# A change to a kernel

A Trainium2 kernel in Tile. Each change is traced through the code before it is run; then its result is given, and at the end why.

## The inputs

From the reference program:

~~~python
D_MODEL = 1024
BATCH = 1
SEQ = 512
DEPTH = 4
CHUNK = 64
QBLOCK = 128
ROPE_THETA = 10000.0
NORM_EPS = 1e-6
N_MIXERS = 3
A_HEADS = 8
A_QK_DIM = 64
A_V_DIM = 2 * A_QK_DIM
A_WIDTH = A_HEADS * A_V_DIM
A_QK_WIDTH = A_HEADS * 2 * A_QK_DIM
A_IN = 2 * A_QK_WIDTH + A_WIDTH + A_WIDTH
B_WIDTH = D_MODEL
B_CONV = 31
B_IN = 3 * B_WIDTH
C_HEADS = 8
C_NOPE = 128
C_ROPE = 64
C_QK = C_NOPE + C_ROPE
C_V = 128
C_Q_LORA = 256
C_KV_LORA = 128
C_WIDTH = C_HEADS * C_V
C_IN = C_Q_LORA + C_KV_LORA + C_ROPE + C_WIDTH
N_A = (DEPTH + 2) // 3
N_B = (DEPTH + 1) // 3
N_C = DEPTH // 3
DEPTH_2 = 2
GRID_W = 64
CTX_LEN = 256
N_EVEN = (DEPTH_2 + 1) // 2
N_ODD = DEPTH_2 // 2
EPS = 1e-6
CHUNK_2 = 128
D_A = D_MODEL
A_GROUPS = 8
A_GROUP_DIM = D_A // A_GROUPS
D_B = D_MODEL
HYENA_ORDER = 2
SHORT_CONV = 3
FILTER_EMB = 33
FILTER_BANDS = (FILTER_EMB - 1) // 2
FILTER_HIDDEN = 64
DECAY_TARGET = 1e-2
FAST_DECAY_PCT = 0.3
SLOW_DECAY_PCT = 1.5
HEAD_DIM = 128
N_HEADS = D_MODEL // HEAD_DIM
def setup_inputs(seed=0):
    out = dict(first_inputs(seed))
    for name, value in second_inputs(seed + 1).items():
        if name != "x":
            out[name + "_2"] = value
    return out
def setup_inputs(seed=0):
    import zlib
    import numpy as np
    out = dict(_drawn_inputs(seed))
    spreads = {}
    factors = {'b_b_in': 3.141,
     'b_conv_b': 2.937,
     'b_ln_b': 4.838,
     'c_norm_g': 4.516,
     'c_cq_norm_g': 7.579,
     'c_ckv_norm_g': 4.888,
     'c_q_norm_g': 6.356,
     'c_k_norm_g': 6.575,
     'gmlp_ln_g_2': 3.204,
     'gmlp_ln_b_2': 3.15,
     'gmlp_b_s_2': 193.39}
    for name, (base, spread) in spreads.items():
        noise = np.random.default_rng([zlib.crc32(name.encode()), seed]).standard_normal(out[name].shape)
        drawn = base * np.exp(spread * noise) if base else spread * noise
        out[name] = __import__('jax').numpy.asarray(drawn.astype(out[name].dtype))
    for name, factor in factors.items():
        out[name] = (out[name] * factor).astype(out[name].dtype)
    return out
~~~

## The kernel

This version passes the check below. Parts that the changes do not touch are left out, as marked.

~~~python
import math
from contextlib import ExitStack
from itertools import chain
import numpy as np
import concourse.bass as bass
import concourse.tile as tile
from concourse import mybir
from concourse.masks import make_identity
F32 = mybir.dt.float32
F32R = mybir.dt.float32r
BF16 = mybir.dt.bfloat16
AF = mybir.ActivationFunctionType
ALU = mybir.AluOpType
AX = mybir.AxisListType
PSUM = bass.MemoryType.PSUM
DRAM = bass.MemoryType.DRAM
P = 128
EPS = 1e-6
def f(ap):
    return ap.bitcast(F32)
class Ctx:
    pass
def setup(es, tc, A, index):
    k = Ctx()
    k.tc, k.nc, k.A, k.index = tc, tc.nc, A, index
    nc = tc.nc
    k.const = es.enter_context(tc.tile_pool(name="const", bufs=1))
    k.dram = es.enter_context(tc.tile_pool(name="dram", bufs=1, space=DRAM))
    k.psp = es.enter_context(tc.tile_pool(name="psp", bufs=1, space=PSUM))
    k.ident = k.const.tile([P, P], F32, name="ident")
    make_identity(nc, k.ident)
# ... lines 32 to 59 left out
def ps(k, tag, bufs=1, pool=None):
    return (pool or k.lps).tile([P, 512], F32, tag=tag, name=tag, bufs=bufs)
def mmps(k):
    return k.psp.tile([P, 512], F32, tag="mm", name="mm", bufs=2)
def tps(k):
    return k.psp.tile([P, 512], F32, tag="tp", name="tp", bufs=1)
def s2(k, w=512, dt=F32):
    return k.tmp.tile([P, w], dt, tag="s2", name="s2", bufs=k.s2_bufs)
def st(k, w=8, tag="st"):
    return k.st.tile([P, w], F32, tag=tag, name=tag, bufs=16)
# ... lines 70 to 72 left out
def split(k, H, L, src, act=True):
    nc = k.nc
    if act:
        nc.scalar.activation(out=H, in_=src, func=AF.Copy)
    else:
        nc.vector.tensor_copy(out=H, in_=src)
    nc.vector.tensor_tensor(out=L, in0=src, in1=f(H), op=ALU.subtract)
def wload(k, ap, n, nk, raws=None):
    nc = k.nc
    per = max(1, 1024 // n)
    out = []
    for k0 in range(0, nk, per):
        kk = min(per, nk - k0)
        if raws:
            raw = raws[k0 // per]
        else:
            raw = k.raw.tile([P, kk * n], F32, tag="raw", name="raw", bufs=k.raw_bufs)
            nc.sync.dma_start(out=raw, in_=ap[:, k0 * n:(k0 + kk) * n])
        H = k.wsp.tile([P, kk * n], F32R, tag="wh", name="wh", bufs=k.w_bufs)
        L = k.wsp.tile([P, kk * n], F32R, tag="wl", name="wl", bufs=k.w_bufs)
        split(k, H, L, raw)
        for t in range(kk):
            out.append((H[:, t * n:(t + 1) * n], L[:, t * n:(t + 1) * n]))
    return out
def together(k, calls):
    last = calls[0]()
    with k.tc.high_priority():
        for c in calls[1:]:
            i = c()
            k.tc.add_manual_dep(i.ins, last.ins.name, mybir.DependencyInfo(
                mybir.DependencyClass.NoSync, mybir.DependencyReason.DATA), reason="together")
            last = i
def cut(pair, a, n):
    return pair[0][:, a:a + n], pair[1][:, a:a + n]
def mm3(k, out, terms):
    n = len(terms)
    for i, ((sh, sl), (mh, ml)) in enumerate(terms):
        k.nc.tensor.matmul(out=out, lhsT=sh, rhs=mh, start=(i == 0), stop=False)
        k.nc.tensor.matmul(out=out, lhsT=sh, rhs=ml, start=False, stop=False)
        k.nc.tensor.matmul(out=out, lhsT=sl, rhs=mh, start=False, stop=(i == n - 1))
class Tr:
    def __init__(self, k, nk=8, n=512, pool=None, tag="T", bufs=None, per=4):
        self.pool, self.tag, self.bufs = pool or k.tpool, tag, bufs or k.t_bufs
        self.nk, self.n, self.per = nk, n, per
        self.p = [None] * (-(-nk // per))
    def piece(self, i):
        if self.p[i] is None:
            w = min(self.per, self.nk - self.per * i)
            self.p[i] = tuple(self.pool.tile([P, w, self.n], F32R, tag=self.tag, name=self.tag + c, bufs=self.bufs)
                              for c in "hl")
        return self.p[i]
    def at(self, kk, lo=0, n=None):
        h, l = self.piece(kk // self.per)
        n = self.n - lo if n is None else n
        return h[:, kk % self.per, lo:lo + n], l[:, kk % self.per, lo:lo + n]
def power(k, ss, w, mult, add, tag="st"):
    nc = k.nc
    a = st(k, w, tag)
    nc.vector.tensor_scalar(out=a, in0=ss, scalar1=mult, scalar2=add, op0=ALU.mult, op1=ALU.add)
    r = st(k, w, tag)
    nc.gpsimd.tensor_tensor(out=r, in0=a, in1=k.neghalf[:, 0:w], op=ALU.pow)
    return r
def row_rstd(k, xm, j):
    ss = st(k, 1)
    k.nc.scalar.activation(out=j, in_=xm, func=AF.Square, accum_out=ss)
    return power(k, ss, 1, 1.0 / 1024, EPS)
def norm_T(k, xm, g, T, m, b=None):
# ... lines 140 to 142 left out
    sl = slice(m * P, (m + 1) * P)
    for hf in range(2):
        hs = slice(512 * hf, 512 * hf + 512)
        if hf:
            nc.vector.tensor_scalar(out=xn[:, hs], in0=xm[:, hs], scalar1=r, scalar2=None, op0=ALU.mult)
        else:
            nc.scalar.activation(out=xn[:, hs], in_=xm[:, hs], func=AF.Copy, scale=r)
    for hf in range(2):
        t = k.nbank() if k.nbank else tps(k)
        for q in range(4):
            c = 4 * hf + q
            nc.tensor.transpose(out=t[:, q * P:(q + 1) * P], in_=xn[:, c * P:(c + 1) * P], identity=k.ident)
        H, L = T.piece(hf)
        t3 = t.rearrange("p (q t) -> p q t", q=4)
        if b is None:
            for q in range(4):
                c = 4 * hf + q
                nc.scalar.activation(out=H[:, q, sl], in_=t3[:, q], func=AF.Copy, scale=g[:, c:c + 1])
            for q in range(4):
                c = 4 * hf + q
                nc.vector.scalar_tensor_tensor(out=L[:, q, sl], in0=t3[:, q], scalar=g[:, c:c + 1], in1=f(H[:, q, sl]),
                                               op0=ALU.mult, op1=ALU.subtract)
        else:
            w3 = s2(k).rearrange("p (q t) -> p q t", q=4)
            for q in range(4):
                c = 4 * hf + q
                if hf:
                    nc.vector.tensor_scalar(out=w3[:, q], in0=t3[:, q], scalar1=g[:, c:c + 1], scalar2=b[:, c:c + 1],
                                            op0=ALU.mult, op1=ALU.add)
                else:
                    nc.scalar.activation(out=w3[:, q], in_=t3[:, q], func=AF.Identity, scale=g[:, c:c + 1],
                                         bias=b[:, c:c + 1])
            split(k, H[:, :, sl], L[:, :, sl], w3)
def tok_mm(k, T, m, w, off=0, ks=None):
    p = mmps(k)
    n = w[0][0].shape[-1]
    mm3(k, p[:, 0:n], [(T.at(off + i, m * P, P), w[i]) for i in range(len(w))])
    return p
def add_out(*a, **kw):
    for _ in add_out_steps(*a, **kw):
        pass
def add_out_steps(k, W, T, nk=8, x=None, nt=4, gate=None, after=None, order=None, off=0, lag=2):
# ... lines 185 to 187 left out
    for g in range(2):
        w = wload(k, W[g], 512, nk)
        for m in range(nt):
            if g == 0 and order:
                order(m)
            y = tok_mm(k, T, m, w, off)
# ... lines 194 to 196 left out
            else:
                t = s2(k)
# ... lines 199 to 202 left out
            yield
# ... lines 204 to 206 left out
def turns(*gens):
    gens = [(iter(g[0]), g[1]) if isinstance(g, tuple) else (iter(g), 1) for g in gens]
    while gens:
        for g in list(gens):
            for _ in range(g[1]):
                if g in gens and next(g[0], True):
                    gens.remove(g)
        yield
def run(*gens):
    for _ in turns(*gens):
        pass
class Late(list):
    def flush(self):
        now, self[:] = self[:], []
        for d in now:
            d()
def grp(w, cols):
    kk = w.shape[0] // 128
    return np.concatenate([w[:, a:b] for a, b in cols], 1).reshape(kk, 128, -1).transpose(1, 0, 2).reshape(128, -1)
def grps(w, groups):
    return np.ascontiguousarray(np.stack([grp(w, c) for c in groups]))
def col(v):
    return np.asarray(v).reshape(-1, 128).T
def rope_np(seq, dim):
    inv = (np.float32(1.0) / (np.float32(10000.0) ** (np.arange(0, dim, 2, dtype=np.float32) / np.float32(dim))))
    ang = np.arange(seq, dtype=np.float32)[:, None] * inv[None, :].astype(np.float32)
    return np.cos(ang.astype(np.float32)), np.sin(ang.astype(np.float32))
def prep(i):
    i = {n: np.asarray(v) for n, v in i.items()}
    A = {}
    vecs, index, off = ([], []), {}, [0, 0]
    def addvec(name, v, s=0):
        c = col(v)
        index[name] = (s, off[s], c.shape[1])
        vecs[s].append(c)
        off[s] += c.shape[1]
    A["x"] = np.ascontiguousarray(i["x"][0].reshape(4, 128, 1024))
# ... lines 244 to 252 stand in the diff
        addvec(f"a_sub_{j}", i["a_sub_norm_g"][j])
    A["a_qk_g"] = np.concatenate([i["a_q_norm_g"], i["a_k_norm_g"]], 1)
    A["a_lam"] = np.stack([i["a_lam_q1"], i["a_lam_k1"], i["a_lam_q2"], i["a_lam_k2"]], 1)
    c, s = rope_np(512, 64)
    A["rope"] = np.ascontiguousarray(np.stack([c, s]).reshape(2, 4, 128, 32).transpose(2, 0, 1, 3))
    A["b_in"] = grps(i["b_w_in"][0], [[(128 * c, 128 * c + 128), (1024 + 128 * c, 1152 + 128 * c)] for c in range(8)]
                     + [[(2048 + 256 * g, 2304 + 256 * g)] for g in range(4)])
    A["b_out"] = grps(i["b_w_out"][0], [[(0, 512)], [(512, 1024)]])
    for n in ("b_norm_g", "b_b_in", "b_conv_w", "b_conv_b", "b_ln_g", "b_ln_b", "c_norm_g"):
        addvec(n, i[n][0])
    wc = i["c_w_in"][0]
    A["c_in0"] = grps(wc, [[(0, 448)]])
    A["c_in1"] = grps(wc, [[(448 + 256 * g, 704 + 256 * g)] for g in range(4)])
    A["c_uq"] = grps(i["c_w_uq"][0], [[(384 * u, 384 * u + 128), (384 * u + 192, 384 * u + 320),
                                       (384 * u + 128, 384 * u + 192), (384 * u + 320, 384 * u + 384)]
# ... lines 268 to 281 left out
def second(i, A, addvec):
# ... lines 283 to 286 left out
    for l in range(2):
# ... lines 288 to 294 left out
        for p in range(6):
            A[f"f_dn_{l}_{p}"] = grps(dn[max(0, 512 * p - 256):512 * p + 256], [[(0, 512)], [(512, 1024)]])
# ... lines 297 to 334 left out
def hyena_consts(n, A):
# ... lines 336 to 345 left out
    kk = np.arange(n // 2)
    om = math.pi * (2 * kk + 1) / (2 * n)
    sg = np.where(kk % 2 == 0, 1.0, -1.0)
    mc = np.cos(np.outer(order, om))
    ms = -sg * np.sin(np.outer(order, om))
    for nm, m in (("c", mc), ("s", ms)):
        A[f"h_m{nm}_{n}"] = np.ascontiguousarray(m.reshape(n // 128, 128, n // 2).transpose(1, 0, 2).astype(f32))
    kf = np.concatenate([kk, n - 1 - kk])
    om = math.pi * (2 * kf + 1) / (2 * n)
    sg = np.where(kf % 2 == 0, 1.0, -1.0)
    th = np.outer(np.arange(n // 2) + 0.5, om)
    cp = np.cos(th) + sg * np.sin(th)
    cm = np.cos(th) - sg * np.sin(th)
# ... lines 359 to 362 left out
def sa(k, w=512, tag="sa"):
    return k.lay.tile([P, w], F32, tag=tag, name=tag, bufs=2)
def chunk_mask(k):
    mask = k.lay.tile([P, 512], F32, name="mask", bufs=1)
    k.nc.gpsimd.memset(mask, 0.0)
    k.nc.gpsimd.memset(mask[0:64, 448:512], -1e30)
    return mask
def softmax_exp(k, mask, e, s, scale, mn, sm):
    n = s.shape[-1]
    k.nc.vector.tensor_tensor_reduce(out=e, in0=s, in1=mask[:, 512 - n:512], scale=-scale, scalar=3e38, op0=ALU.add,
                                     op1=ALU.min, accum_out=mn)
    k.nc.scalar.activation(out=e, in_=e, func=AF.Exp, scale=-1.0, bias=mn, accum_out=sm)
def a_tables(k, j):
    nc, A = k.nc, k.A
    rows = s2(k)[:, 0:128]
    nc.sync.dma_start(out=rows, in_=A["a_qk_g"][j:j + 1, :].broadcast_to([P, 128]))
    C = k.lay.tile([P, 4, 2, 64], F32, tag="a_C", name="a_C", bufs=1)
    S = k.lay.tile([P, 4, 2, 64], F32, tag="a_S", name="a_S", bufs=1)
    rope = k.rope
    for t in range(2):
        for hf in range(2):
            cs = slice(32 * hf, 32 * hf + 32)
            ot = slice(32 - 32 * hf, 64 - 32 * hf)
            gown = rows[:, 64 * t + 32 * hf:64 * t + 32 * hf + 32].unsqueeze(1).to_broadcast([P, 4, 32])
            goth = rows[:, 64 * t + 32 - 32 * hf:64 * t + 64 - 32 * hf].unsqueeze(1).to_broadcast([P, 4, 32])
            nc.vector.tensor_tensor(out=C[:, :, t, cs], in0=rope[:, 0, :, :], in1=gown, op=ALU.mult)
            nc.vector.scalar_tensor_tensor(out=S[:, :, t, cs], in0=rope[:, 1, :, :], scalar=(-1.0 if hf == 0 else 1.0),
                                           in1=goth, op0=ALU.mult, op1=ALU.mult)
    return C, S
def a_lambda(k, j, lam_init):
    nc, A = k.nc, k.A
    r = s2(k)[:, 0:256].rearrange("p (a b) -> p a b", a=4)
    nc.sync.dma_start(out=r, in_=A["a_lam"][j:j + 1].broadcast_to([P, 4, 64]))
    pr = s2(k)[:, 0:128].rearrange("p (a b) -> p a b", a=2)
    s = k.lay.tile([P, 4], F32, tag="a_lams", name="a_lams", bufs=1)
    nc.vector.tensor_tensor(out=pr, in0=r[:, 0:3:2, :], in1=r[:, 1:4:2, :], op=ALU.mult)
    nc.vector.tensor_reduce(out=s[:, 0:2], in_=pr, axis=AX.X, op=ALU.add)
    nc.scalar.activation(out=s[:, 0:2], in_=s[:, 0:2], func=AF.Exp)
    nc.vector.scalar_tensor_tensor(out=s[:, 2:3], in0=s[:, 1:2], scalar=-lam_init, in1=s[:, 0:1],
                                   op0=ALU.add, op1=ALU.subtract)
    return s[:, 2:3]
def layer_a(k, j, lam_init, T, after, w0=None):
    nc, A = k.nc, k.A
    C, S = a_tables(k, j)
    nlam = a_lambda(k, j, lam_init)
    subg = k.lay.tile([P, 1], F32, tag="a_subg", name="a_subg", bufs=1)
    nc.vector.tensor_scalar(out=subg, in0=vec(k, f"a_sub_{j}"), scalar1=0.5 * (1.0 - lam_init), scalar2=None,
                            op0=ALU.mult)
# ... lines 411 to 527 stand in the diff
    nc, A = k.nc, k.A
    cw = k.lay.tile([P, 31, 8], F32, tag="b_cw", name="b_cw")
    nc.vector.tensor_scalar(out=cw, in0=vec(k, "b_conv_w").rearrange("p (t c) -> p t c", t=31), scalar1=0.5,
                            scalar2=None, op0=ALU.mult)
    hb = k.lay.tile([P, 24], F32, tag="b_hb", name="b_hb")
    nc.vector.tensor_scalar(out=hb, in0=vec(k, "b_b_in"), scalar1=0.5, scalar2=None, op0=ALU.mult)
    qb = k.lay.tile([P, 24], F32, tag="b_qb", name="b_qb")
    nc.vector.tensor_scalar(out=qb, in0=vec(k, "b_b_in"), scalar1=0.25, scalar2=None, op0=ALU.mult)
    hgb = k.lay.tile([P, 2, 8], F32, tag="b_hgb", name="b_hgb")
    nc.vector.tensor_scalar(out=hgb[:, 0], in0=vec(k, "b_ln_g"), scalar1=0.5, scalar2=None, op0=ALU.mult)
    nc.vector.tensor_scalar(out=hgb[:, 1], in0=vec(k, "b_ln_b"), scalar1=0.5, scalar2=None, op0=ALU.mult)
    bin_, cb, lg, lb = (vec(k, n) for n in ("b_b_in", "b_conv_b", "b_ln_g", "b_ln_b"))
    tok = [k.tpool.tile([P, 2, 1024], F32, tag="T", name="b_tok", bufs=k.t_bufs) for _ in range(2)]
    gate = [k.tpool.tile([P, 4, 512], F32, tag="T", name="b_gate", bufs=k.t_bufs) for _ in range(2)]
    def beside(n):
        for _ in range(n):
            next(side, None)
    def chan(w, off, pb=2):
        p = mmps(k)
        mm3(k, p, [(cut(w[kk], off, P), T.at(kk)) for kk in range(8)])
        return p
    def conv(cs, us):
        acc = [(ps(k, "b_c", 2), k.lay.tile([P, 512], F32, tag="b_p" + str(c % 2), name="b_p", bufs=1)) for c in cs]
        for t in range(31):
            for c, u, (av, ap) in zip(cs, us, acc):
# ... lines 553 to 559 left out
                else:
                    q = k.lay.tile([P, 512], F32, tag=f"b_m{c % 2}", name="b_m", bufs=4) if t else ap
                    nc.scalar.activation(out=q, in_=uk, func=AF.Copy, scale=w)
# ... lines 563 to 565 left out
        for c, (av, ap) in zip(cs, acc):
            o = k.lay.tile([P, 512], F32, tag="b_a" + str(c % 2), name="b_a", bufs=2)
            nc.vector.tensor_tensor(out=o, in0=av, in1=ap, op=ALU.add)
            sums.append(o)
        return cs, sums
    def turn(cs, accs):
        for c, acc in zip(cs, accs):
            t = ps(k, "bt", 2)
            for m in range(4):
                nc.tensor.transpose(out=t[:, m * P:(m + 1) * P], in_=acc[:, m * P:(m + 1) * P], identity=k.ident)
            for m2 in range(2):
                nc.scalar.activation(out=tok[m2][:, :, c * P:(c + 1) * P],
                                     in_=t[:, 256 * m2:256 * m2 + 256].rearrange("p (m q) -> p m q", m=2), func=AF.Copy)
    last = None
    ws = [wload(k, A["b_in"][c], 256, 8) for c in range(2)]
    for cu in range(4):
        us = []
        for c in (2 * cu, 2 * cu + 1):
            w = ws.pop(0)
            b = chan(w, P)
            th = s2(k)
            nc.scalar.activation(out=th, in_=b, func=AF.Tanh, scale=0.5, bias=hb[:, 8 + c:9 + c])
            a = chan(w, 0)
            ab = s2(k)
# ... lines 590 to 592 left out
            nc.vector.scalar_tensor_tensor(out=u[:, 30:542], in0=th, scalar=1.0, in1=ab, op0=ALU.add, op1=ALU.mult)
            us.append(u)
            ws.append(wload(k, A["b_in"][c + 2], 256, 8))
            beside(10)
            if c % 2 and last:
                turn(*last)
        last = conv((2 * cu, 2 * cu + 1), us)
    for g in range(4):
        w = ws.pop(0) if ws else wload(k, A["b_in"][8 + g], 256, 8)
        for c2 in range(2):
            c = 2 * g + c2
            p = chan(w, c2 * P)
            th = s2(k)
            nc.scalar.activation(out=th, in_=p, func=AF.Tanh, scale=0.5, bias=hb[:, 16 + c:17 + c])
            gb = s2(k)
            nc.scalar.activation(out=gb, in_=p, func=AF.Identity, scale=0.25, bias=qb[:, 16 + c:17 + c])
            nc.vector.scalar_tensor_tensor(out=gate[c // 4][:, c % 4], in0=th, scalar=1.0, in1=gb, op0=ALU.add, op1=ALU.mult)
            beside(2)
    turn(*last)
    for m in range(4):
        tm = tok[m // 2][:, m % 2]
        s6 = k.lay.tile([P, 2, 6], F32, tag="b_s6", name="b_s6", bufs=2)
        mv = st(k, 2)
# ... lines 616 to 618 left out
        r = power(k, mv[:, 1:2], 1, 1.0, EPS)
        nc.vector.tensor_scalar(out=tm, in0=tm, scalar1=mv[:, 0:1], scalar2=r, op0=ALU.subtract, op1=ALU.mult)
    for _ in side:
        pass
    O = Tr(k)
    for c in range(8):
        t = ps(k, "bt", 2)
        for m in range(4):
            nc.tensor.transpose(out=t[:, m * P:(m + 1) * P], in_=tok[m // 2][:, m % 2, c * P:(c + 1) * P],
                                identity=k.ident)
        th = s2(k)
        nc.scalar.activation(out=th, in_=t, func=AF.Tanh, scale=hgb[:, 0, c:c + 1], bias=hgb[:, 1, c:c + 1])
        z = s2(k)
        nc.scalar.activation(out=z, in_=t, func=AF.Identity, scale=lg[:, c:c + 1], bias=lb[:, c:c + 1])
        nc.vector.scalar_tensor_tensor(out=z, in0=th, scalar=1.0, in1=z, op0=ALU.add, op1=ALU.mult)
        nc.gpsimd.tensor_tensor(out=z, in0=z, in1=gate[c // 4][:, c % 4], op=ALU.mult)
        H, L = O.at(c)
        split(k, H, L, z)
    add_out(k, A["b_out"], O, after=after)
def layer_c(k, T, after):
    nc, A = k.nc, k.A
    sc = 192.0 ** -0.5
    rows = k.lay.tile([P, 2, 64], F32, tag="c_rows", name="c_rows")
    nc.sync.dma_start(out=rows, in_=A["c_rope_g"].broadcast_to([P, 2, 64]))
    C = k.lay.tile([P, 2, 4, 64], F32, tag="c_C", name="c_C")
    S = k.lay.tile([P, 2, 4, 64], F32, tag="c_S", name="c_S")
    for t in range(2):
        for hf in range(2):
            a, b = 32 * hf, 32 - 32 * hf
            nc.vector.tensor_tensor(out=C[:, t, :, a:a + 32], in0=k.rope[:, 0],
                                    in1=rows[:, t, a:a + 32].unsqueeze(1).to_broadcast([P, 4, 32]), op=ALU.mult)
            nc.vector.scalar_tensor_tensor(out=S[:, t, :, a:a + 32], in0=k.rope[:, 1],
                                           scalar=(-1.0 if hf == 0 else 1.0),
                                           in1=rows[:, t, b:b + 32].unsqueeze(1).to_broadcast([P, 4, 32]),
# ... lines 653 to 661 left out
    mask = chunk_mask(k)
    ga = [k.tpool.tile([P, 2, 1024], F32, tag="T", name="c_ga", bufs=k.t_bufs) for _ in range(2)]
    def rope(out, x, t, m, nh):
        for hf in range(2):
            a, b = 32 * hf, 32 - 32 * hf
            nc.vector.tensor_tensor(out=out[:, :, a:a + 32], in0=x[:, :, b:b + 32],
                                    in1=S[:, t, m, a:a + 32].unsqueeze(1).to_broadcast([P, nh, 32]), op=ALU.mult)
        t1 = k.lay.tile([P, nh, 64], F32, tag="c_t1", name="c_t1", bufs=2)
        nc.vector.tensor_tensor(out=t1, in0=x, in1=C[:, t, m].unsqueeze(1).to_broadcast([P, nh, 64]), op=ALU.mult)
        nc.vector.tensor_tensor(out=out, in0=out, in1=t1, op=ALU.add)
    lp = Late()
    def turn_c(m, cn, kr):
        t = tps(k)
        for q in range(3):
            nc.tensor.transpose(out=t[:, q * P:(q + 1) * P], in_=cn[:, q * P:(q + 1) * P], identity=k.ident)
        nc.tensor.transpose(out=t[:, 384:512], in_=kr.rearrange("p a b -> p (a b)"), identity=k.ident)
        sl = slice(m * P, (m + 1) * P)
        w3 = s2(k)[:, 0:384].rearrange("p (q t) -> p q t", q=3)
        nc.vector.tensor_tensor(out=w3, in0=t[:, 0:384].rearrange("p (q t) -> p q t", q=3),
                                in1=gl.unsqueeze(2).to_broadcast([P, 3, P]), op=ALU.mult)
        H, L = cT.piece(0)
        split(k, H[:, 0:3, sl], L[:, 0:3, sl], w3)
        split(k, H[:, 3, sl], L[:, 3, sl], t[:, 384:512])
    w = wload(k, A["c_in0"][0], 448, 8)
    for m in range(4):
        p = tok_mm(k, T, m, w)
        lp.flush()
        ss = st(k, 3)
        sq = s2(k)
        for i, (a, n) in enumerate(((0, 256), (256, 128), (384, 64))):
            nc.scalar.activation(out=sq[:, a:a + n], in_=p[:, a:a + n], func=AF.Square, scale=n ** -0.5,
                                 accum_out=ss[:, i:i + 1])
        r = power(k, ss, 3, 1.0, EPS)
        cn = s2(k)
        for i, (a, n) in enumerate(((0, 256), (256, 128), (384, 64))):
# ... lines 697 to 699 left out
        rope(kr[:, 0:1], cn[:, 384:448].unsqueeze(1), 1, m, 1)
        nc.vector.tensor_copy(out=kr[:, 1], in_=kr[:, 0])
        lp.append(lambda m=m, cn=cn, kr=kr: turn_c(m, cn, kr))
    lp.flush()
    O = Tr(k)
    units = {}
    def gates(g):
        w = wload(k, A["c_in1"][g], 256, 8)
        for m in range(4):
            p = tok_mm(k, T, m, w)
            th = s2(k, 256)
            nc.scalar.activation(out=th, in_=p[:, 0:256], func=AF.Tanh, scale=0.5)
            nc.vector.scalar_tensor_tensor(out=ga[m // 2][:, m % 2, 256 * g:256 * g + 256], in0=th, scalar=1.0,
                                           in1=p[:, 0:256], op0=ALU.add, op1=ALU.mult)
            yield
    def proj(u):
# ... lines 716 to 720 left out
        def turn_q(m, qn, qr):
            t = tps(k)
            for q in range(2):
                nc.tensor.transpose(out=t[:, q * P:(q + 1) * P], in_=qn[:, q * P:(q + 1) * P], identity=k.ident)
            for h in range(2):
                nc.tensor.transpose(out=t[:, (2 + h) * P:(3 + h) * P], in_=f(qr[:, h].rearrange("p a b -> p (a b)")),
                                    identity=k.ident)
            sl = slice(m * P, (m + 1) * P)
            nc.scalar.activation(out=qT[:, :, sl], in_=t[:, 0:256].rearrange("p (h t) -> p h t", h=2), func=AF.Copy,
                                 scale=qg)
            nc.scalar.activation(out=qrT[:, :, sl], in_=t[:, 256:512].rearrange("p (h t) -> p h t", h=2), func=AF.Copy)
        def turn_k(m, kn):
            t = tps(k)
            for h in range(2):
                nc.tensor.transpose(out=t[:, h * P:(h + 1) * P], in_=kn[:, h * P:(h + 1) * P], identity=k.ident)
            nc.scalar.activation(out=kT[:, :, m * P:(m + 1) * P], in_=t[:, 0:256].rearrange("p (h t) -> p h t", h=2), func=AF.Copy,
                                 scale=kg)
        w = wload(k, A["c_uq"][u], 384, 2)
        for m in range(4):
            p = tok_mm(k, cT, m, w)
            lp.flush()
            sq = s2(k)
            nc.scalar.activation(out=sq[:, 0:384], in_=p[:, 0:384], func=AF.Square)
            ss = st(k, 4)
            nc.vector.tensor_reduce(out=ss[:, 0:2], in_=sq[:, 0:256].rearrange("p (h d) -> p h d", h=2), axis=AX.X,
                                    op=ALU.add)
            nc.vector.tensor_reduce(out=ss[:, 2:4], in_=sq[:, 256:384].rearrange("p (h d) -> p h d", h=2), axis=AX.X,
                                    op=ALU.add)
            nc.vector.tensor_scalar(out=ss[:, 2:4], in0=ss[:, 2:4], scalar1=2.0, scalar2=None, op0=ALU.mult)
            r = power(k, ss, 4, 1.0 / 128, EPS)
            qn = s2(k)
            for h in range(2):
                nc.vector.tensor_scalar(out=qn[:, h * P:(h + 1) * P], in0=p[:, h * P:(h + 1) * P],
                                        scalar1=r[:, h:h + 1], scalar2=None, op0=ALU.mult)
            xr = k.lay.tile([P, 2, 64], F32, tag="c_xr", name="c_xr", bufs=2)
            nc.vector.tensor_tensor(out=xr, in0=p[:, 256:384].rearrange("p (h d) -> p h d", h=2),
                                    in1=r[:, 2:4].unsqueeze(2).to_broadcast([P, 2, 64]), op=ALU.mult)
            xo = qn[:, 256:384].rearrange("p (h d) -> p h d", h=2)
            rope(xo, xr, 0, m, 2)
            qr = k.lay.tile([P, 2, 2, 64], F32R, tag="c_qr", name="c_qr", bufs=2)
            split(k, qr[:, :, 0], qr[:, :, 1], xo)
            lp.append(lambda m=m, qn=qn, qr=qr: turn_q(m, qn, qr))
            yield
        w = wload(k, A["c_ukv"][u], 512, 1)
        for m in range(4):
            p = tok_mm(k, cT, m, w, off=2)
            lp.flush()
            sl = slice(m * P, (m + 1) * P)
            nc.scalar.activation(out=v[:, m, :], in_=p[:, 256:512], func=AF.Copy)
            ss = st(k, 2)
            sq = s2(k)
            for h in range(2):
                nc.scalar.activation(out=sq[:, h * P:(h + 1) * P], in_=p[:, h * P:(h + 1) * P], func=AF.Square,
                                     accum_out=ss[:, h:h + 1])
            r = power(k, ss, 2, 1.0 / 128, EPS)
            kn = s2(k)
# ... lines 777 to 779 left out
            lp.append(lambda m=m, kn=kn: turn_k(m, kn))
            yield
    late = Late()
    def attn(u, i):
        qT, qrT, kT, v = units[u]
        n = (i + 1) * P
        o = ps(k, "o")
        sm = st(k, 2, "sta")
        def mix(h, e):
            t = ps(k, "tq")
            for b in range(i + 1):
                nc.tensor.transpose(out=t[:, b * P:(b + 1) * P], in_=e[:, b * P:(b + 1) * P], identity=k.ident)
            wT = k.lay.tile([P, 512], F32, tag="c_wT", name="c_wT", bufs=2)
            nc.vector.tensor_copy(out=wT[:, 0:n], in_=t[:, 0:n])
            late.append(lambda: sum_up(h, wT))
        def sum_up(h, wT):
            for b in range(i + 1):
                nc.tensor.matmul(out=o[:, h * P:(h + 1) * P], lhsT=wT[:, b * P:(b + 1) * P],
# ... lines 798 to 800 left out
            rz = st(k, 2, "sta")
            nc.vector.reciprocal(out=rz, in_=sm)
            og = k.lay.tile([P, 256], F32, tag="c_og", name="c_og", bufs=2)
            for h in range(2):
                c = (2 * u + h) * P
                nc.vector.scalar_tensor_tensor(out=og[:, h * P:(h + 1) * P], in0=o[:, h * P:(h + 1) * P],
                                               scalar=rz[:, h:h + 1], in1=ga[i // 2][:, i % 2, c:c + P],
                                               op0=ALU.mult, op1=ALU.mult)
            late.append(lambda: turn(og))
        def turn(og):
            t = ps(k, "tq")
            for h in range(2):
                nc.tensor.transpose(out=t[:, h * P:(h + 1) * P], in_=og[:, h * P:(h + 1) * P], identity=k.ident)
            H, L = O.piece(u // 2)
            a = 2 * (u % 2)
            Hs, Ls = H[:, a:a + 2, i * P:n], L[:, a:a + 2, i * P:n]
            t3 = t[:, 0:256].rearrange("p (h t) -> p h t", h=2)
            nc.scalar.activation(out=Hs, in_=t3, func=AF.Copy, scale=0.5)
            nc.vector.scalar_tensor_tensor(out=Ls, in0=t3, scalar=half, in1=f(Hs), op0=ALU.mult, op1=ALU.subtract)
        for h in range(2):
            s = ps(k, "sc", 3)
# ... lines 822 to 824 left out
            mn = st(k, 1, "sta")
            e = k.lay.tile([P, 512], F32, tag="c_e", name="c_e", bufs=3)
            softmax_exp(k, mask, e[:, 0:n], s[:, 0:n], sc, mn, sm[:, h:h + 1])
            late.flush()
            late.append(lambda h=h, e=e: mix(h, e))
            yield
    def ahead(m):
        if m < 3:
            run(attn(3, m + 1))
            late.flush()
        else:
            late.flush()
            late.flush()
            late.flush()
    run(proj(0), chain(*(gates(g) for g in range(4))))
# ... lines 840 to 844 left out
def mod_setup(k, pool):
    nc = k.nc
    c = vec(k, "c2")
    th = s2(k)[:, 0:16]
# ... lines 849 to 900 left out
def mod_gate(k, pool, l, which, s, tag):
    nc = k.nc
    g = pool.tile([P, 1024], F32, tag=tag, name=tag)
    for h in range(2):
        t = tps(k)
        for b in range(4):
            c = 24 * which + 16 + 4 * h + b
            nc.tensor.transpose(out=t[:, b * P:(b + 1) * P], in_=k.modT[l][:, c:c + 1, s].to_broadcast([P, P]),
                                identity=k.ident)
# ... lines 910 to 934 left out
def hyena_filter(k, n, pool, psum, out, j):
    nc, A = k.nc, k.A
# ... lines 937 to 944 left out
    def room(tag, bufs=1):
# ... lines 946 to 948 left out
    def features():
# ... lines 950 to 955 left out
        sc = pool.tile([P, 4], F32, tag="h_sc", name="h_sc")
# ... lines 957 to 1050 left out
        nc.vector.reciprocal(out=D, in_=D)
    return features(), matrices(), groups()
def hyena_tables(k, n, pool, exact):
    nc, A = k.nc, k.A
    h = n // 2
    out = {}
    for nm, nb, w in (("f", h // P, 2 * n), ("i", n // P, 2 * h)):
        src = A[f"h_{nm}_{n}"]
        if exact:
            T = pool.tile([P, nb, w], F32, tag="h_" + nm, name="h_" + nm)
            nc.sync.dma_start(out=T, in_=src)
            out[nm] = (T, None)
        else:
            H = pool.tile([P, nb, w], F32R, tag="h_" + nm + "h", name="h_" + nm + "h")
            L = pool.tile([P, nb, w], F32R, tag="h_" + nm + "l", name="h_" + nm + "l")
# ... lines 1066 to 1072 left out
def conv_input(k, pool, psum, n, spec, o, cg, z, exact):
# ... lines 1074 to 1087 left out
    for c in range(2):
# ... lines 1089 to 1097 left out
        t3 = t[:, 0:2 * nb * P].rearrange("p (q c) -> p q c", c=P)
# ... lines 1099 to 1103 left out
def long_conv(k, pool, psum, n, tabs, D, o, cg, z, ready, exact, skip, out, then=None):
# ... lines 1105 to 1116 left out
    def forward(kt):
        p = ps(k, "uv", 2, psum)
        for s in range(2):
            ob = p[:, 256 * s:256 * s + 256]
            sl = slice(s * n + kt * P, s * n + kt * P + P)
# ... lines 1122 to 1140 left out
    def back(kt):
        for c in range(2):
            for s in range(2):
                ob = acc[c][:, h * s:h * s + h]
                sl = slice(s * h, (s + 1) * h)
# ... lines 1146 to 1173 left out
        self.n, self.xs, self.T, self.gate = n, xs, T, gate
# ... lines 1175 to 1178 left out
def gmlp(k, S, G, psum):
    nc, A = k.nc, k.A
# ... lines 1181 to 1205 left out
    for hh in range(2):
        O = Tr(k, nk=4, n=n, pool=G, tag="g_O", bufs=2)
# ... lines 1208 to 1230 left out
def hyena(k, S, pool, psum, spec, D, exact, after=None):
    nc, A = k.nc, k.A
# ... lines 1233 to 1262 left out
    for cg in range(4):
# ... lines 1264 to 1275 left out
        O = Tr(k, nk=2, n=n, pool=pool, tag="y_O", bufs=2)
# ... lines 1277 to 1281 left out
    nc, A = k.nc, k.A
# ... lines 1283 to 1313 left out
def layer_attn(k, T, Tc, gate, after, opool):
    nc, A = k.nc, k.A
    sc = 128.0 ** -0.5
    L = k.lay
# ... lines 1318 to 1321 left out
    C = L.tile([P, 2, 4, P], F32, tag="t_C", name="t_C")
    S = L.tile([P, 2, 4, P], F32, tag="t_S", name="t_S")
# ... lines 1324 to 1334 left out
    def normed(p, nh, t, m, rot):
        n = nh * P
        sq = s2(k, n)
        nc.scalar.activation(out=sq, in_=p[:, 0:n], func=AF.Square)
        ss = st(k, nh)
# ... lines 1340 to 1357 left out
    lp = Late()
# ... lines 1359 to 1370 left out
        lp.append(lambda m=m, o=o: turn_k(m, o))
# ... lines 1372 to 1388 left out
    O = Tr(k, pool=opool(), tag="t_O", bufs=4)
    scores = k.lps.tile([P, 1536], F32, name="sc")
    late = Late()
    def attn(g, i):
        o = ps(k, "o")
        sm = st(k, 4, "sta")
        def mix(h, e):
            wT = L.tile([P, 768], F32, tag="t_wT", name="t_wT", bufs=2)
            for a, n in ((0, 4), (4, 2)):
                t = tps(k) if a else ps(k, "tq")
                for b in range(n):
                    nc.tensor.transpose(out=t[:, b * P:(b + 1) * P], in_=e[:, (a + b) * P:(a + b + 1) * P],
                                        identity=k.ident)
                if a:
                    nc.vector.tensor_copy(out=wT[:, a * P:(a + n) * P], in_=t[:, 0:n * P])
                else:
                    nc.scalar.activation(out=wT[:, 0:n * P], in_=t[:, 0:n * P], func=AF.Copy)
            late.append(lambda: sum_up(h, wT))
        def sum_up(h, wT):
# ... lines 1408 to 1412 left out
            rz = st(k, 4, "sta")
            nc.vector.reciprocal(out=rz, in_=sm)
            og = L.tile([P, 512], F32, tag="t_og", name="t_og", bufs=2)
# ... lines 1416 to 1419 left out
        def turn(og):
            t = ps(k, "tq")
            for h in range(4):
                nc.tensor.transpose(out=t[:, h * P:(h + 1) * P], in_=og[:, h * P:(h + 1) * P], identity=k.ident)
            H, Lo = O.piece(g)
            sl = slice(i * P, (i + 1) * P)
            split(k, H[:, :, sl], Lo[:, :, sl], t.rearrange("p (h t) -> p h t", h=4))
# ... lines 1427 to 1459 left out
def first_block(k):
    k.raw_bufs, k.w_bufs, k.t_bufs, k.s2_bufs, k.s4_bufs = 2, 5, 8, 4, 2
    norms = ["a_norm_0", "b_norm_g", "c_norm_g", "a_norm_1"]
    with Scope(k, raw=None, wsp=None, tpool=None, tmp=None, st=None):
# ... lines 1464 to 1469 left out
                t = k.tpool.tile([P, 2, 1024], F32, tag="T", name="w_first", bufs=k.t_bufs)
# ... lines 1471 to 1476 left out
        T = Tr(k)
        for m in range(4):
            norm_T(k, k.x[:, m], vec(k, norms[0]), T, m)
            if m == 0:
                w0 = wload(k, None, 512, 8, raws)
        for i in range(4):
# ... lines 1483 to 1491 left out
                    k.nbank = lambda: ps(k, "sc", 3)
# ... lines 1493 to 1501 left out
            T = T2
def second_block(k, out):
    nc, A = k.nc, k.A
# ... lines 1505 to 1515 left out
    with Scope(k, raw=None, wsp=None, tmp=None, st=None):
        with Scope(k, side="right", cx=None):
# ... lines 1518 to 1530 left out
            T = Tr(k)
# ... lines 1532 to 1546 left out
        T = T2
        c1 = Scope(k, side="right", cx=None)
        c1.__enter__()
        T1 = Tr(k, n=256, pool=k.cx, tag="Tc", bufs=4)
        with Scope(k, lay=None, lps=PSUM):
# ... lines 1552 to 1561 left out
        T = T2
        T2 = Tr(k)
        with Scope(k, lay=None, lps=PSUM):
            turn = [0]
# ... lines 1566 to 1576 left out
        T = T2
        with Scope(k, lay=None, lps=PSUM):
# ... lines 1579 to 1602 left out
~~~

## The check

Each version is built for the chip and then run in the instruction-level simulator with its race detector on. The run must end, and the outputs must be finite and agree with the reference within bounds. A version can fail by a data race, a semaphore race, a deadlock, NaN or inf, wrong values, a read of memory that it has not written, or a refusal by the build. The simulator fills memory that was never written with NaN and refuses most reads of bytes that still belong to an earlier tile. Tile gives a tile its slot at its first write; tiles of one tag take their slots in the order in which the code first writes them, while other ready work may be reordered; a deadlock over slots is found when the kernel is built. The race detector takes semaphore waits and drains, with what follows from them, as order. Queue order serves between TensorE's matmuls and transposes, except in the row-tile case below; on another engine it does not order a compute instruction's write after an earlier compute instruction's read, whatever the distance. It also counts as data races, when nothing orders them, two engines on one PSUM bank and 32-partition quadrant, reads included; two matmuls from different row tiles of one tiling mode into one bank and quadrant; and two Pool instructions in which different Q7 cores both read or both write the same 16 partitions, the cores being counted from each operand's start partition. A wait on an engine's compute instruction covers its earlier compute instructions. Most reads of SBUF or PSUM bytes last written under another tensor's name are refused, padding included.

## Change 1, to the kernel above

~~~diff
--- before.py
+++ after.py
@@ -244,9 +244,8 @@
     for j in range(2):
         w = i["a_w_in"][j]
         gs = []
-        for u in range(4):
-            gs.append([(256 * u, 256 * u + 256), (1024 + 256 * u, 1280 + 256 * u)])
-            gs.append([(2048 + 256 * u, 2304 + 256 * u), (3072 + 256 * u, 3328 + 256 * u)])
+        for u in range(8):
+            gs.append([(1024 * p + 128 * u, 1024 * p + 128 * u + 128) for p in range(4)])
         A[f"a_in_{j}"] = grps(w, gs)
         A[f"a_out_{j}"] = grps(i["a_w_out"][j], [[(0, 512)], [(512, 1024)]])
         addvec(f"a_norm_{j}", i["a_norm_g"][j])
@@ -411,117 +410,109 @@
     O = Tr(k)
     units = {}
     mask = chunk_mask(k)
+    lp = Late()
     def proj(u):
-        qk = tuple(k.lay.tile([P, 4, 512], F32R, tag="a_qk" + c, name="a_qk" + c, bufs=1) for c in "hl")
-        v = k.lay.tile([P, 4, 256], F32, tag="a_v", name="a_v", bufs=2)
-        ga = k.lay.tile([P, 4, 256], F32, tag="a_g", name="a_g", bufs=2)
+        qk = tuple(k.lay.tile([P, 2, 512], F32R, tag="a_qk" + c, name="a_qk" + c, bufs=2) for c in "hl")
+        v = k.lay.tile([P, 4, P], F32, tag="a_v", name="a_v", bufs=2)
+        ga = k.lay.tile([P, 4, P], F32, tag="a_g", name="a_g", bufs=2)
         units[u] = (qk, v, ga)
-        w = w0 if w0 and u == 0 else wload(k, A[f"a_in_{j}"][2 * u], 512, 8)
+        def turn(m, qn):
+            tr = tps(k)
+            for q in range(2):
+                nc.tensor.transpose(out=tr[:, q * P:(q + 1) * P], in_=qn[:, q * P:(q + 1) * P], identity=k.ident)
+            sl = slice(m * P, (m + 1) * P)
+            split(k, qk[0][:, :, sl], qk[1][:, :, sl], tr[:, 0:256].rearrange("p (h t) -> p h t", h=2))
+        w = w0 if w0 and u == 0 else wload(k, A[f"a_in_{j}"][u], 512, 8)
         for m in range(4):
             p = tok_mm(k, T, m, w)
-            t2 = s2(k)
-            nc.scalar.activation(out=t2, in_=p, func=AF.Square)
-            ss = st(k, 8)
-            nc.vector.tensor_reduce(out=ss, in_=t2.rearrange("p (h d) -> p h d", h=8), axis=AX.X, op=ALU.add)
-            r = power(k, ss, 8, 1.0 / 64, EPS)
-            qn = s2(k)
+            lp.flush()
+            t2 = s2(k, 256)
+            nc.scalar.activation(out=t2, in_=p[:, 0:256], func=AF.Square)
+            ss = st(k, 4)
+            nc.vector.tensor_reduce(out=ss, in_=t2.rearrange("p (h d) -> p h d", h=4), axis=AX.X, op=ALU.add)
+            r = power(k, ss, 4, 1.0 / 64, EPS)
+            nc.scalar.activation(out=v[:, m, :], in_=p[:, 256:384], func=AF.Copy)
+            th = s2(k, 128)
+            nc.scalar.activation(out=th, in_=p[:, 384:512], func=AF.Tanh, scale=0.5)
+            nc.vector.scalar_tensor_tensor(out=ga[:, m, :], in0=th, scalar=1.0, in1=p[:, 384:512],
+                                           op0=ALU.add, op1=ALU.mult)
+            qn = k.lay.tile([P, 256], F32, tag="a_qn", name="a_qn", bufs=3)
             nc.vector.tensor_tensor(
-                out=qn.rearrange("p (h d) -> p h d", h=8), in0=p.rearrange("p (h d) -> p h d", h=8),
-                in1=r.unsqueeze(2).to_broadcast([P, 8, 64]), op=ALU.mult)
-            q4 = qn.rearrange("p (t h d) -> p t h d", t=2, h=4)
-            t24 = t2.rearrange("p (t h d) -> p t h d", t=2, h=4)
+                out=qn.rearrange("p (h d) -> p h d", h=4), in0=p[:, 0:256].rearrange("p (h d) -> p h d", h=4),
+                in1=r.unsqueeze(2).to_broadcast([P, 4, 64]), op=ALU.mult)
+            q4 = qn.rearrange("p (t h d) -> p t h d", t=2, h=2)
+            t24 = t2.rearrange("p (t h d) -> p t h d", t=2, h=2)
             for hf in range(2):
                 a, b = 32 * hf, 32 - 32 * hf
                 nc.vector.tensor_tensor(out=t24[:, :, :, a:a + 32], in0=q4[:, :, :, b:b + 32],
-                                        in1=S[:, m, :, a:a + 32].unsqueeze(2).to_broadcast([P, 2, 4, 32]), op=ALU.mult)
-            nc.vector.tensor_tensor(out=q4, in0=q4, in1=C[:, m].unsqueeze(2).to_broadcast([P, 2, 4, 64]), op=ALU.mult)
+                                        in1=S[:, m, :, a:a + 32].unsqueeze(2).to_broadcast([P, 2, 2, 32]), op=ALU.mult)
+            nc.vector.tensor_tensor(out=q4, in0=q4, in1=C[:, m].unsqueeze(2).to_broadcast([P, 2, 2, 64]), op=ALU.mult)
             nc.vector.tensor_tensor(out=qn, in0=qn, in1=t2, op=ALU.add)
-            tr = tps(k)
-            for q in range(4):
-                nc.tensor.transpose(out=tr[:, q * P:(q + 1) * P], in_=qn[:, q * P:(q + 1) * P], identity=k.ident)
-            sl = slice(m * P, (m + 1) * P)
-            split(k, qk[0][:, :, sl], qk[1][:, :, sl], tr.rearrange("p (h t) -> p h t", h=4))
-            yield
-        w = wload(k, A[f"a_in_{j}"][2 * u + 1], 512, 8)
-        for m in range(4):
-            p = tok_mm(k, T, m, w)
-            nc.scalar.activation(out=v[:, m, :], in_=p[:, 0:256], func=AF.Copy)
-            th = s2(k, 256)
-            nc.scalar.activation(out=th, in_=p[:, 256:512], func=AF.Tanh, scale=0.5)
-            nc.vector.scalar_tensor_tensor(out=ga[:, m, :], in0=th, scalar=1.0, in1=p[:, 256:512],
-                                           op0=ALU.add, op1=ALU.mult)
+            lp.append(lambda m=m, qn=qn: turn(m, qn))
             yield
     late = Late()
     def attn(u, i):
         qk, v, ga = units[u]
         n = (i + 1) * P
-        o = ps(k, "o")
-        def mix(h, e):
+        if i == 1:
+            lp.flush()
+        def mix(e):
             t = ps(k, "tq", 2)
+            o = ps(k, "o")
             for b in range(i + 1):
                 nc.tensor.transpose(out=t[:, b * P:(b + 1) * P], in_=e[:, 1, b * P:(b + 1) * P], identity=k.ident)
             wT = sa(k)
             nc.scalar.activation(out=wT[:, 0:n], in_=t[:, 0:n], func=AF.Copy)
             for b in range(i + 1):
-                nc.tensor.matmul(out=o[:, h * P:(h + 1) * P], lhsT=wT[:, b * P:(b + 1) * P],
-                                 rhs=v[:, b, h * P:(h + 1) * P], start=(b == 0), stop=(b == i))
-            if h == 0:
-                return
-            ss = st(k, tag="sta", w= 2)
-            for h in range(2):
-                sq = sa(k, 128, "sa1")
-                nc.scalar.activation(out=sq, in_=o[:, h * P:(h + 1) * P], func=AF.Square, accum_out=ss[:, h:h + 1])
-            r = power(k, ss, 2, 1.0 / 128, EPS, "sta")
-            og = sa(k, 256, "sa2")
-            for h in range(2):
-                nc.vector.scalar_tensor_tensor(out=og[:, h * P:(h + 1) * P], in0=o[:, h * P:(h + 1) * P],
-                                               scalar=r[:, h:h + 1], in1=ga[:, i, h * P:(h + 1) * P],
-                                               op0=ALU.mult, op1=ALU.mult)
-            late.append(lambda: turn(og))
+                nc.tensor.matmul(out=o[:, 0:P], lhsT=wT[:, b * P:(b + 1) * P], rhs=v[:, b], start=(b == 0), stop=(b == i))
+            ss = st(k, tag="sta", w=1)
+            sq = sa(k, 128, "sa1")
+            nc.scalar.activation(out=sq, in_=o[:, 0:P], func=AF.Square, accum_out=ss)
+            r = power(k, ss, 1, 1.0 / 128, EPS, "sta")
+            og = sa(k, 128, "sa2")
+            nc.vector.scalar_tensor_tensor(out=og, in0=o[:, 0:P], scalar=r, in1=ga[:, i], op0=ALU.mult, op1=ALU.mult)
+            late.append((lambda: turn(og)) if u == 7 else lambda: late.append(lambda: turn(og)))
         def turn(og):
             t = ps(k, "tq", 2)
-            for h in range(2):
-                nc.tensor.transpose(out=t[:, h * P:(h + 1) * P], in_=og[:, h * P:(h + 1) * P], identity=k.ident)
-            H, L = O.piece(u // 2)
-            a = 2 * (u % 2)
-            Hs, Ls = H[:, a:a + 2, i * P:n], L[:, a:a + 2, i * P:n]
-            t3 = t[:, 0:256].rearrange("p (h t) -> p h t", h=2)
-            nc.scalar.activation(out=Hs, in_=t3, func=AF.Copy, scale=subg)
-            nc.vector.scalar_tensor_tensor(out=Ls, in0=t3, scalar=subg, in1=f(Hs), op0=ALU.mult, op1=ALU.subtract)
-        for h in range(2):
-            e = k.lay.tile([P, 2, 512], F32, tag="e", name="e", bufs=3)
-            mn = st(k, tag="sta", w= 2)
-            sm = st(k, tag="sta", w= 2)
-            sc = k.lps.tile([P, 2, 512], F32, tag="sc", name="sc", bufs=1)
-            calls = []
-            for j, (a, b) in enumerate(((0, 0), (0, 1), (1, 0))):
-                for m in (1, 0):
-                    r = slice(64 * m, 64 * m + 64)
-                    calls.append(lambda j=j, m=m, q=qk[a][r, h, i * P:n], kk=qk[b][r, 2 + h, 0:n]: nc.tensor.matmul(
-                        out=sc[:, m, 0:n], lhsT=q, rhs=kk, start=(j == 0), stop=(j == 2)))
-            together(k, calls)
-            for m in range(2):
-                softmax_exp(k, mask, e[:, m, 0:n], sc[:, m, 0:n], 0.125, mn[:, m:m + 1], sm[:, m:m + 1])
-            rz = st(k, tag="sta", w= 2)
-            nc.vector.reciprocal(out=rz, in_=sm)
-            c1 = st(k, tag="sta", w= 1)
-            nc.vector.tensor_tensor(out=c1, in0=rz[:, 1:2], in1=nlam, op=ALU.mult)
-            nc.vector.tensor_scalar(out=e[:, 0, 0:n], in0=e[:, 0, 0:n], scalar1=rz[:, 0:1], scalar2=None, op0=ALU.mult)
-            nc.vector.scalar_tensor_tensor(out=e[:, 1, 0:n], in0=e[:, 1, 0:n], scalar=c1, in1=e[:, 0, 0:n],
-                                           op0=ALU.mult, op1=ALU.add)
-            late.flush()
-            late.append(lambda h=h, e=e: mix(h, e))
-            yield
+            nc.tensor.transpose(out=t[:, 0:P], in_=og, identity=k.ident)
+            H, L = O.piece(u // 4)
+            Hs, Ls = H[:, u % 4, i * P:n], L[:, u % 4, i * P:n]
+            nc.scalar.activation(out=Hs, in_=t[:, 0:P], func=AF.Copy, scale=subg)
+            nc.vector.scalar_tensor_tensor(out=Ls, in0=t[:, 0:P], scalar=subg, in1=f(Hs), op0=ALU.mult, op1=ALU.subtract)
+        e = k.lay.tile([P, 2, 512], F32, tag="e", name="e", bufs=3)
+        mn = st(k, tag="sta", w=2)
+        sm = st(k, tag="sta", w=2)
+        sc = k.lps.tile([P, 2, 512], F32, tag="sc", name="sc", bufs=1)
+        calls = []
+        for c, (a, b) in enumerate(((0, 0), (0, 1), (1, 0))):
+            for m in (1, 0):
+                r = slice(64 * m, 64 * m + 64)
+                calls.append(lambda c=c, m=m, q=qk[a][r, 0, i * P:n], kk=qk[b][r, 1, 0:n]: nc.tensor.matmul(
+                    out=sc[:, m, 0:n], lhsT=q, rhs=kk, start=(c == 0), stop=(c == 2)))
+        together(k, calls)
+        for m in range(2):
+            softmax_exp(k, mask, e[:, m, 0:n], sc[:, m, 0:n], 0.125, mn[:, m:m + 1], sm[:, m:m + 1])
+        rz = st(k, tag="sta", w=2)
+        nc.vector.reciprocal(out=rz, in_=sm)
+        c1 = st(k, tag="sta", w=1)
+        nc.vector.tensor_tensor(out=c1, in0=rz[:, 1:2], in1=nlam, op=ALU.mult)
+        nc.vector.tensor_scalar(out=e[:, 0, 0:n], in0=e[:, 0, 0:n], scalar1=rz[:, 0:1], scalar2=None, op0=ALU.mult)
+        nc.vector.scalar_tensor_tensor(out=e[:, 1, 0:n], in0=e[:, 1, 0:n], scalar=c1, in1=e[:, 0, 0:n],
+                                       op0=ALU.mult, op1=ALU.add)
+        late.flush()
+        late.append(lambda: mix(e))
+        yield
     def ahead(m):
         if m < 3:
-            run(attn(3, m + 1))
+            run(attn(7, m + 1))
+            late.flush()
         else:
-            late.flush()
-            late.flush()
+            for _ in range(3):
+                late.flush()
     run(proj(0))
-    for u in range(3):
+    for u in range(7):
         run(chain(*(attn(u, i) for i in range(4)), proj(u + 1)))
-    run(attn(3, 0))
+    run(attn(7, 0))
     add_out(k, A[f"a_out_{j}"], O, after=after, order=ahead)
 TAPS_POOL = 12
 def layer_b(k, T, after, side):
~~~

### Trace

1. The diff in order.
   - `prep`: `a_in_{j}` keeps 8 groups of 512 columns, each now q, k, v, gate (128 each) of one head.
   - `proj`: `a_qkh/a_qkl` go from [P,4,512] bufs 1 to [P,2,512] bufs 2. `a_v` and `a_g` go to [P,4,128]. New tag `a_qn` has bufs 3. Transposes are deferred through `lp`, and one weight load serves each unit.
   - `attn`: one head; `o` is taken inside `mix`; tags `sta`, `sa1`, `sa2`, `e`, `sc`, `tq`; `turn` is deferred one more flush unless u == 7; `lp.flush()` at i == 1.
   - `ahead` and the driver: 8 units, an extra `late.flush()` per m, three at m = 3.

2. Columns. For u=3 the group is 384:512, 1408:1536, 2432:2560, 3456:3584. With q, k, v and gate each 1024 wide and a head 128 wide, that is head 3 of each. `grps` gives [8, 128, 4096], the old shape, so `wload(...[u], 512, 8)` and a preloaded `w0` match in size. The `w0` DMA is on left-out lines; group 0 is still one 512-wide group.

3. Shapes in `proj`. `p[:, 0:256]` is q then k: four groups of 64, so `ss` width 4 is right. `q4` is t=2, h=2, d=64. `S[:, m, :, a:a+32]` is [P,2,32], unsqueezed and broadcast to [P,2,2,32]; `C[:, m]` goes to [P,2,2,64]. Both halves write all 256 columns of `t2` before `qn + t2`, after the reduce has read the squares. v comes from 256:384 and gate from 384:512. The Pool instruction in `power` touches SBUF only.

4. Does the transposed layout fit the score matmuls? `turn` transposes qn columns 0:128 (q) and 128:256 (k) into `tr[:, 0:256]`, and the split puts q in `qk[.][:, 0]`, k in `[:, 1]`. `attn` reads `qk[a][r, 0, i*P:n]` and `qk[b][r, 1, 0:n]` with r of 64 rows per half. Term m writes bank m of `sc`, so the two row tiles stay in separate banks. The product terms are hh, hl, lh. They match.

5. Is each qk block written before its reader? After `run(proj(0))`, turns 0 to 2 are out and turn(0,3) waits in `lp`. attn(0,0) reads only 0:128. proj(1) m=0 then does `tok_mm` and `lp.flush()`, issuing turn(0,3), and appends turn(1,0). attn(0,1) flushes turn(1,0), which writes unit 1's tile. proj(1) m=1 finds `lp` empty; m=2 issues turn 1, m=3 issues turn 2. attn(0,3) reads 0:512, all written. For the last unit, attn(7,0) reads 0:128; attn(7,1) flushes turn(7,3) before its matmuls. Every block has its writer earlier in the code.

6. Could two qk slots deadlock? Unit u+2's first write is turn(u+2,0), issued in attn(u+1,1). Outside its own turns, where the split reads H back, all readers of unit u's qk belong to attn(u,0..3), earlier. The last write to unit u+1, turn(u+1,3), comes in proj(u+2) m=0, also earlier. Two slots suffice.

7. `a_v` and `a_g`, bufs 2, have late readers: mix(u,3) runs in attn(u+1,0)'s `late.flush()`. `turns` steps attention first, so this precedes proj(u+2) m=0, which first writes the third tiles. Closed by that order.

8. `a_qn`: qn(m) is read by turn(m), flushed before qn(m+1) is taken, or at attn i=1. At most one older tile is waiting, against 3 slots. `tp` with one slot: transposes then split, no tile held over. `s2`: t2 and th per step against 4.

9. The delayed output turn and `sa2`, bufs 2. Number attention steps s. Step s+1 runs mix(s) and appends a wrapper. Step s+2 has the wrapper append turn(s), then mix(s+1) writes og(s+1). Step s+3's list is [turn(s), wrapper(s+1), mix(s+2)], so og(s) is read before og(s+2) is written. Two slots hold with no spare, but without a cycle.

10. The switch at u=7. On entering attn(7,0), `late` is [turn(6,1), wrapper(6,2), mix(6,3)]. After it: [turn(6,2), wrapper(6,3), mix(7,0)]. In `ahead(0)`, attn(7,1) flushes: turn(6,2), turn(6,3) appended, mix(7,0) appends turn(7,0) directly; then mix(7,1) is added. og(7,0) needs og(6,2)'s slot, already read. The outer flush issues turn(6,3), turn(7,0), then mix(7,1), whose og follows both reads.

11. Does `add_out` find each O block complete? For m=0 turn(u,0) is out for all u, turn(7,0) by step 10. `ahead(1)`: attn(7,2) flushes turn(7,1), the outer flush runs mix(7,2). `ahead(2)`: turn(7,2), then mix(7,3). `ahead(3)`: the first flush issues turn(7,3). `order(m)` precedes `tok_mm`. `O.piece(u // 4)` with `u % 4` agrees with `at(kk)` for kk=u. Complete.

12. Closures: each `attn` generator holds its own u, i, n, e, v, ga; `lp` binds m and qn by default and qk by its own `proj`. The loop variable is now c, so j is untouched. The conditional lambda parses as two alternatives, and `flush` empties the list before running it, so nested appends survive.

13. PSUM: mm 2 + tp 1 + o 1 + tq 2 + sc 2 = 8 banks, as before. `o` is first written after `wT` and released by the og product in the same `mix`, so one slot serves. The first attention matmul starts with `start=(b == 0)`; the Trainium skill's PSUM page says such a matmul clears the bank's bits on its quadrants, and only one group lives in `o` now. SBUF: qk equal; v and ga drop 8 KiB, sa2 drops 1 KiB, qn adds 3 KiB. Smaller.

14. Values and weights slots: gate product is (tanh+1)*x with 0.5 in `subg`; `ss` for the output norm is one full 128 sum; v is indexed `v[:, b]`. A `wload` takes 4 of 5 slots, and each next load is issued after the previous weights' last matmul in `proj`, the output load included.

15. Weighing: no fault follows from the printed lines. The riskiest access is the deferred qk transpose of block 3 in the last unit, closed by `if i == 1: lp.flush()` ahead of attn(7,1)'s matmuls; next is the two-slot `sa2`, closed by list order. The forecast is a pass.

Verdict before the run: it passes the check (chance of passing: 90 in 100).

### Result

The version passed the check. It also gave the right result on a Trainium2 chip.

## Why change 1 passed

A near version read memory that it had not written, or went out of bounds:

~~~text
RuntimeError: Attempt to read data for sbuf tensor a_qkh_628 (id: 119) accessed memory that's uninitialized
~~~

From that version to this one:

~~~diff
--- before.py
+++ after.py
@@ -451,10 +451,10 @@
             lp.append(lambda m=m, qn=qn: turn(m, qn))
             yield
-        if u == 0 or u == 7:
-            lp.flush()
     late = Late()
     def attn(u, i):
         qk, v, ga = units[u]
         n = (i + 1) * P
+        if i == 1:
+            lp.flush()
         def mix(e):
             t = ps(k, "tq", 2)
~~~

The driver is `run(chain(*(attn(u, i) for i in range(4)), proj(u + 1)))`: `chain` takes `proj(u + 1)` too, so all four attention steps of unit u precede the next projection. The last turn of each `proj` is only queued by `lp.append(lambda m=m, qn=qn: turn(m, qn))`. `attn(u, 3)` reads q at 384:512 and k at 0:512, so block 3 must be written first. `if i == 1:` with `lp.flush()` issues that turn for every unit before the matmuls of `attn(u, 1)`, while `attn(u, 0)` reads only 0:128.

The near version flushed at the end of `proj` only for `if u == 0 or u == 7:`. For units 1 to 6 the next flush was in `proj(u + 1)`, after `attn(u, 3)`. Unit 1 is the first to be read without its block 3. That tile is the first use of its tag's second slot, so the bytes were unwritten. The message names `a_qkh_628` but neither the reading instruction nor the unit; unit 1, at `attn(1, 3)`, is likely. The rule, that the bytes which these score matmuls read must be written first, comes from the message and the check; the order of issue comes from the code.

The trace in hindsight. The forecast was right, but the schedule behind it was wrong; step 15 still named the deciding line.
Step 5, "proj(1) m=0 then does `tok_mm` and `lp.flush()`, issuing turn(0,3)": attn(0,1) issues it. "attn(0,1) flushes turn(1,0)": proj(1) m=1 does, so "proj(1) m=1 finds `lp` empty" is false too; the turns given there for m=2 and m=3 are right.
Step 6, "issued in attn(u+1,1)": turn(u+2,0) comes in proj(u+2) m=1. "turn(u+1,3), comes in proj(u+2) m=0": it comes in attn(u+1,1). Two slots still suffice.
Step 7, "`turns` steps attention first": one chained generator gives that order.
Step 15, "block 3 in the last unit": the flush matters for all eight units.
The result settles the doubts over slots and `sa2`. Step 2 left the `w0` DMA open on left-out lines.

To carry over. When a transpose is deferred through a queue, check whether the driver chains or interleaves the generators, then find for every unit, first, middle and last, the flush that precedes the first read of the last block.
